# A change to a kernel

A Trainium2 kernel in raw Bass. Each change is traced through the code before it is run; then its result is given, and at the end why.

## The inputs

From the reference program:

~~~python
D_MODEL = 2048
BATCH = 1
SEQ = 256
DEPTH = 1
N_META = 16
CONV_W = D_MODEL // 2
N_CONV_GROUPS = 16
CONV_K = 3
RWKV_W = D_MODEL // 2
HEAD_N = 64
N_RWKV_HEADS = RWKV_W // HEAD_N
DECAY_LORA = 96
AAA_LORA = 96
GATE_LORA = 256
D_FF = 5632
FFN_K = 3
RMS_EPS = 1e-6
GN_EPS = 64e-5
DECAY_SCALE = math.exp(-0.5)
CONV_COLS = 3 * CONV_W
RWKV_COLS = 3 * RWKV_W + DECAY_LORA + AAA_LORA + GATE_LORA
IN_COLS = CONV_COLS + RWKV_COLS
N_MIXERS = 4
HEAD_DIM = 64
N_HEADS = D_MODEL // HEAD_DIM
N_KV_HEADS = N_HEADS // 4
GQA_GROUP = N_HEADS // N_KV_HEADS
WINDOW = 128
Q_BLOCK = 128
DIFF_HEADS = D_MODEL // (2 * HEAD_DIM)
DIFF_V_DIM = 2 * HEAD_DIM
HGRN_HEAD_DIM = 128
HGRN_HEADS = D_MODEL // HGRN_HEAD_DIM
HGRN_CHUNK = 64
IDX_HEADS = 16
IDX_DIM = 64
TOPK_MAX = 256
CONV_WIDTH = 3
NUM_BUCKETS = 32
MAX_DISTANCE = 128
N_SWA = len(range(0, DEPTH, N_MIXERS))
N_DIFF = len(range(1, DEPTH, N_MIXERS))
N_HGRN = len(range(2, DEPTH, N_MIXERS))
SWA_IN = sum(SWA_SPLITS)
def setup_inputs(seed=0):
    out = dict(first_inputs(seed))
    for name, value in second_inputs(seed + 1).items():
        if name != "x":
            out[name + "_2"] = value
    return out
def setup_inputs(seed=0):
    import zlib
    import numpy as np
    out = dict(_drawn_inputs(seed))
    spreads = {}
    factors = {'w_decay_up': 8.0, 'k_k': 7.489, 'ln_x_b': 3.223, 'swa_sinks_2': 5.346}
    for name, (base, spread) in spreads.items():
        noise = np.random.default_rng([zlib.crc32(name.encode()), seed]).standard_normal(out[name].shape)
        drawn = base * np.exp(spread * noise) if base else spread * noise
        out[name] = __import__('jax').numpy.asarray(drawn.astype(out[name].dtype))
    for name, factor in factors.items():
        out[name] = (out[name] * factor).astype(out[name].dtype)
    return out
~~~

## The kernel

This version passes the check below. Parts that the changes do not touch are left out, as marked.

~~~python
import math
from contextlib import ExitStack
import numpy as np
import concourse.bass as bass
from concourse import mybir
F32 = mybir.dt.float32
F32R = mybir.dt.float32r
ALU = mybir.AluOpType
ACT = mybir.ActivationFunctionType
P = 128
D = 2048
KT = D // P
SEQ = 256
N_META = 16
L = SEQ + N_META
D_FF = 5632
FT = D_FF // P
RW = D // 2
RT = RW // P
HEAD = 64
LORA = 96
N_HEADS = 32
# ... lines 23 to 29 left out
TU = L - SEQ
PROJECTIONS = [("w_in", 13, 8), ("w_out", 4, 8), ("gate_up", 22, 8), ("down", 4, 22),
               ("in2", 6, 8), ("out2", 4, 8), ("up2", 22, 8), ("down2", 4, 22)]
# ... lines 33 to 38 left out
RING = 4
# ... lines 40 to 49 left out
C = 64
CHUNK_LENGTHS = [64, 64, 64, 64, 16]
LEVELS = [6, 6, 6, 6, 4]
SLOTS_OF = [["gram", "turn"] + [part + str(l) for l in range(1, LEVELS[c]) for part in "PJ"] + ["update", "output"]
# ... lines 54 to 59 left out
HALVES = {"gram": 2, "turn": 2, "P1": 1, "J1": 2, "P2": 1, "J2": 2, "P3": 1, "J3": 2, "P4": 1, "J4": 2, "P5": 1,
          "J5": 2, "update": 2, "output": 1}
THIRD_HALVES = {**HALVES, "update": 1, "output": 2}
LAST_HALVES = {"gram": 2, "turn": 2, "P1": 2, "J1": 2, "J3": 2, "update": 2, "output": 1, "center": 1, "var": 2}
# ... lines 64 to 100 left out
def program(nc, d):
    with ExitStack() as ctx:
        def sem(name):
            return ctx.enter_context(nc.semaphore(name))
# ... lines 105 to 119 left out
        ident = persistent("ident", [P, P])
        ones = persistent("ones", [P, P])
        bones = persistent("bones", [P, P])
        rstd = persistent("rstd", [P, L])
        rstd_post = persistent("rstd_post", [P, L])
        LENT = base[0] - 4 * L
        sq = persistent("sq", [P, 2, L])
        sq_sum = persistent("sq_sum", [P, L])
        sq_last = persistent("sq_last", [P, 4, L])
        root = at("root", [P, L], F32, base[0] - 4 * L)
        eps = persistent("eps", [P, 1])
# ... lines 131 to 198 left out
        mixf = region("mixf", [P, KT, SEQ], 52224)
# ... lines 200 to 203 left out
        bias = region("bias", [P, N_HEADS, SEQ], 80896)
# ... lines 205 to 214 left out
            small.append(at(name, shape, F32, _o[0]))
            _o[0] += 4 * int(np.prod(shape[1:]))
        sinks, nsinks, negmax, rowsum, rdenom = small
        mix2 = region("mix2", [P, KT, SEQ], 52224)
        ps = ctx.enter_context(nc.psum_tensor("ps", [P, 8, 512], F32))
        landed = [sem(f"landed{i}") for i in range(RING)]
        high_ready, low_ready, chunk_used = sem("high_ready"), sem("low_ready"), sem("chunk_used")
        vec_landed, consts, h_again, lora_landed = sem("vec_landed"), sem("consts"), sem("h_again"), sem("lora_landed")
        h_landed = [sem(f"h_landed{i}") for i in range(8)]
        vec_rest, spare_ready = sem("vec_rest"), sem("spare_ready")
        bias_stored, bias_landed, erow_ready, sinks_landed = (sem("bias_stored"), sem("bias_landed"),
                                                              sem("erow_ready"), sem("sinks_landed"))
        bias_mm = sem("bias_mm")
# ... lines 228 to 233 stand in the diff
        cv_ready, sg_ready, av_ready, act_high, act_low = (sem("cv_ready"), sem("sg_ready"), sem("av_ready"),
                                                           sem("act_high"), sem("act_low"))
        dve_step, z_edge_zero = sem("dve_step"), sem("z_edge_zero")
        yv_ready, y_high, y_low = sem("yv_ready"), sem("y_high"), sem("y_low")
        z_ready = sem("z_ready")
        stored, second_ready = sem("stored"), sem("second_ready")
        pre_act, pre_dve, pre_pe = sem("pre_act"), sem("pre_dve"), sem("pre_pe")
        exp_ready, fac_ready, bk_ready, zeroed = sem("exp_ready"), sem("fac_ready"), sem("bk_ready"), sem("zeroed")
        gram_done, k_masked, b_masked = sem("gram_done"), sem("k_masked"), sem("b_masked")
        k_turned, am_turned, vb_turned, b_turned = (sem("k_turned"), sem("am_turned"), sem("vb_turned"),
                                                    sem("b_turned"))
        kt_ready, vb_ready, bt_ready, tn_ready, tt_ready = (sem("kt_ready"), sem("vb_ready"), sem("bt_ready"),
                                                            sem("tn_ready"), sem("tt_ready"))
# ... lines 247 to 264 left out
        for name, groups, _ in PROJECTIONS:
# ... lines 266 to 270 left out
        def over(ap, tiles):
            return ap.unsqueeze(1).broadcast_to([ap.shape[0], tiles, ap.shape[1]])
        SUMS = [("w_in", L), ("w_out", LG), ("gate_up", LG), ("down", SEQ),
                ("in2", SEQ), ("out2", SEQ), ("up2", SEQ), ("down2", SEQ)]
        SUM = {name: s for s, (name, _) in enumerate(SUMS)}
        TOKENS = dict(SUMS)
        OUTPUTS = ("w_out", "down", "out2", "down2")
        POST_GAIN = {"w_out": "g_post_mix", "down": "g_post_ffn", "out2": "norm1", "down2": "norm3"}
        WIDE = ("down", "out2", "down2")
        SQUARES = {name: KT - 2 if name in OUTPUTS else KT for name in SUM}
        SQ0 = {name: sum(SQUARES[x] for x, _ in SUMS[:s]) for name, s in SUM.items()}
        def sum_parts(name):
            n = TOKENS[name]
            if name in OUTPUTS:
                return [(0, 0, 0, n)]
            first = min(n, 512 - n)
# ... lines 287 to 292 stand in the diff
        T0 = [sum(CHUNK_LENGTHS[:c]) for c in range(N_RC)]
        LAST = N_RC - 1
        TA = T0[LAST - 1]
        TILE_HALF = [slice(0, 4), slice(4, 8)]
        def level(c, l):
            return sum(LEVELS[:c]) + l + 1
        def inner(c, l):
            return sum(LEVELS[:c]) - c + l
        def turned_level(c, l):
            return sum(LEVELS[:c]) - c + l + 1
        def not_last(c, l):
            return sum(LEVELS[:c]) - 2 * c + l
        def bank(b):
            return ps[:, b, :].rearrange("p (f t) -> p f t", f=RT)
# ... lines 307 to 311 left out
        def _(sp):
            def tiles_in(j):
                sp.dma_start(h[:, 2 * j:2 * j + 2, :], d["ht"][:, 2 * j:2 * j + 2, :]).then_inc(h_landed[j], 16)
            constants = [(ones, "ones", consts), (table, "table", consts), (onehot, "onehot", consts),
                         (maskrow, "maskrow", consts), (ident, "ident", consts), (bones, "bones", consts),
# ... lines 317 to 319 left out
            for name, groups, chunks in PROJECTIONS:
                weights = d[name]
                first = FIRST[name]
                if first == 0:
# ... lines 324 to 332 left out
                    for n in range(RING, 4 * RING):
# ... lines 334 to 338 left out
                        for dst, src, sem_of in later[0:2]:
                            sp.dma_start(dst[:], d[src]).then_inc(sem_of, 16)
# ... lines 341 to 348 left out
            for k, tiles in ((0, 4), (4, 4), (8, 4), (12, 2), (14, 2)):
                sp.wait_ge(h_ready, 16 * 3 + k + tiles)
                sp.dma_start(d["out"][:, k:k + tiles, :], h[:, k:k + tiles, TU:L]).then_inc(stored, 16)
            sp.wait_ge(stored, 16 * 5)
        @block.gpsimd
        def _(pool):
# ... lines 355 to 358 left out
            pool.memset(eps[:], RMS_EPS).then_inc(eps_ready, 1)
            pool.memset(sq_last[:, 0, 0:P], 1.0).then_inc(spare_ready, 1)
            pool.wait_ge(eps_ready, 2)
            for s, (name, n) in enumerate(SUMS):
                q0 = SQ0[name]
                def add(k, slot):
                    pool.wait_ge(sq_ready, q0 + k + 1)
                    pool.wait_ge(sq_added, q0 + k)
                    pool.tensor_tensor(sq_sum[:, 0:n], sq_sum[:, 0:n], sq[:, slot, 0:n], ALU.add).then_inc(sq_added, 1)
# ... lines 368 to 370 left out
                pool.tensor_copy(sq_sum[:, 0:n], sq[:, 0, 0:n]).then_inc(sq_added, 1)
# ... lines 372 to 375 left out
                if name == "in2":
# ... lines 377 to 379 left out
                    for i in range(N_PAIRS):
# ... lines 381 to 383 left out
                        pool.tensor_copy(sc[:, i % 2, :, QB:2 * QB + 130:QB + 129],
                                         nsinks[:, first:first + 5:4].unsqueeze(2).broadcast_to([P, 2, 2])).then_inc(sink_ready, 1)
# ... lines 386 to 402 left out
        def _(act):
            def high(n, slot):
# ... lines 405 to 409 left out
                    if n >= RING:
                        act.wait_ge(chunk_used, n - RING + 1)
                act.activation(wh[:, slot], raw[:, slot], ACT.Copy).then_inc(high_ready, 1)
            def highs(first, count, slot=0):
                if isinstance(first, int):
                    count = clamp(first, count)
                for c in range(count):
                    high(first + c, (slot + c) % RING)
            def clamp(first, count):
                return max(0, min(count, N_CHUNKS - first))
            def square(src, index, n):
                if index >= 2:
                    act.wait_ge(sq_added, index - 1)
# ... lines 423 to 433 stand in the diff
                square(h[:, k, t0:t0 + n], SQ0[name] + k, n)
            def opening(name, tile):
                first = FIRST[name]
                for c in range(8):
                    tile(2 * c)
                    tile(2 * c + 1)
                    if first:
                        if c >= 2:
                            highs(first + 2 * c, 2, 2 * c % RING)
                        continue
                    if c == 0:
                        highs(0, 2)
                    elif c < 3:
                        highs(1 + c, 1, 1 + c)
                    else:
                        highs(4 + c - 3, 1, (c - 3) % RING)
                if first:
                    highs(first + 16, 1)
                    take_root(name)
                    highs(first + 17, 2, 1)
                else:
                    highs(9, 3, 1)
                    take_root(name)
            def mix_group(name, g, src, n):
                if g == 3:
                    x = OUTPUTS.index(name)
                    for k in range(4):
# ... lines 461 to 466 left out
                        else:
                            act.activation(sq_last[:, k - 2, 0:n], ps[:, 4 + k, 0:n], ACT.Square).then_inc(last_sq, 1)
                    return
                if name in WIDE:
                    b = 4 * (g % 2)
                    act.wait_ge(chunk_used, FIRST[name] + (g + 1) * CHUNKS[name])
                    act.activation(second[:], ps[:, b:b + 4, SEQ:2 * SEQ], ACT.Copy).then_inc(second_ready, 1)
                act.wait_ge(group_read, G0[name] + g + 1)
                for k in range(4 * g, 4 * g + 4):
                    square(src[:, k, :], SQ0[name] + k, n)
                act.wait_ge(sq_ready, SQ0[name] + 4 * g + 4)
                for k in range(4 * g, 4 * g + 4):
                    act.activation(src[:, k, :], src[:, k, :], ACT.Copy, scale=vcol(POST_GAIN[name], k)).then_inc(gained, 1)
            def kept(name):
                return min(FIRST[name] + 4 * CHUNKS[name] + RING - 1, N_CHUNKS)
            def plain(name, evacuate, skipped=0, stops={}, ahead=0, late=0):
                first, per = FIRST[name], CHUNKS[name]
                for g in range(skipped, GROUPS[name]):
                    start = first + g * per + RING
                    count = clamp(start, per)
                    if g == 0:
                        start, count = start + ahead, count + late - ahead
                    if g == 1:
                        start, count = start + late, count - late
                    if name in OUTPUTS and g == GROUPS[name] - 1:
                        count = min(count, per - 1)
                        act.activation(warmed[:, 2 + OUTPUTS.index(name):3 + OUTPUTS.index(name)], eps[:], ACT.Sqrt)
                    head = min(count, 1)
                    highs(start, head, start % RING)
                    if g and g - 1 not in stops:
                        evacuate(g - 1)
                    if count - head > 8:
                        more(start + head, count - head)
                    else:
                        highs(start + head, count - head, (start + head) % RING)
# ... lines 502 to 505 left out
            def more(first, count):
                slot = first % RING
                with act.Fori(0, count // RING) as i:
                    highs(i * RING + first, RING, slot)
                highs(first + count // RING * RING, count % RING, slot)
# ... lines 511 to 513 left out
            act.activation(warmed[:, 1:2], eps[:], ACT.Sqrt)
# ... lines 515 to 521 left out
            highs(12, 8)
# ... lines 523 to 526 left out
            def rates(half):
                act.wait_ge(pre_pe, 1 + half)
                for f in range(4 * half, 4 * half + 4):
                    last = act.activation(b_[:, f], ps[:, 4 + f % 4, 0:L], ACT.Sigmoid, bias=vcol("a0", f))
                last.then_inc(pre_act, 1)
            def decay_rates(half):
                act.wait_ge(pre_pe, 3 + half)
                for f in range(4 * half, 4 * half + 4):
                    last = act.activation(sw[:, f], ps[:, f % 4, 0:L], ACT.Sigmoid, bias=vcol("w0", f))
                last.then_inc(pre_act, 1)
            def lengths(half):
                act.wait_ge(pre_pe, 5 + half)
                act.activation(rkr[:, TILE_HALF[half]], ps[:, 4:8, 0:L], ACT.Sqrt).then_inc(pre_act, 1)
            highs(20, 2)
            rates(0)
            highs(22, 3, 2)
            rates(1)
            highs(25, 3, 1)
            highs(28, 2)
            decay_rates(0)
            highs(30, 3, 2)
# ... lines 548 to 550 left out
            highs(33, 3, 1)
            highs(36, 2)
            lengths(0)
            highs(38, 3, 2)
            lengths(1)
            highs(41, 3, 1)
            def decays(c):
# ... lines 558 to 561 left out
                act.activation(pe1[:, :, 1:n + 1], cum[:, :, t0:t0 + n], ACT.Exp, scale=-DECAY_SCALE).then_inc(exp_ready, 1)
                act.activation(pinv[:, :, 0:n], cum[:, :, t0:t0 + n], ACT.Exp, scale=DECAY_SCALE).then_inc(exp_ready, 1)
            highs(44, 8)
            act.wait_ge(pre_dve, 3)
            decays(0)
            highs(52, 8)
            def refill(s):
                g = ENDED.get(s - 2)
                if g in (9, 12):
                    half = (g - 9) // 3
                    act.wait_ge(yv_ready, half + 1)
                    act.activation(ych[:, TILE_HALF[half]], bg[:], ACT.Copy).then_inc(y_high, 1)
                for n in USED[s]:
                    high(n + RING, n % RING)
            def squares_of_y(c):
# ... lines 577 to 579 left out
                act.activation(kn[:, :, t0:t0 + n], b[:, :, 0:n], ACT.Copy).then_inc(ysq_ready, 1)
            def spread_of_y(c):
                n = CHUNK_LENGTHS[c]
                act.wait_ge(spread_done, c + 1)
                act.activation(ysq[c][:, :, 0:n], bank(7)[:, :, 0:n], ACT.Sqrt, scale=1.0 / HEAD,
                               bias=gn_eps[:, 0:1]).then_inc(yroot_ready, 1)
            def gates(half):
                act.wait_ge(pre_pe, 7 + half)
                act.wait_ge(bk_ready, 2 * N_RC)
                act.activation(gate[:, TILE_HALF[half]], ps[:, 0:4, 0:LG], ACT.Copy)
                for f in range(4 * half, 4 * half + 4):
                    last = act.activation(gatew[:, f], ps[:, f % 4, 0:LG], ACT.Copy, scale=vcol("ln_w", f))
                last.then_inc(pre_act, 1)
            for c in range(N_RC):
                n, t0 = CHUNK_LENGTHS[c], T0[c]
                refill(SLOT[c, "gram"])
                if c < LAST:
                    act.wait_ge(k_turned, c + 1)
                    act.activation(kt[:], bank(6), ACT.Copy).then_inc(kt_ready, 1)
                act.wait_ge(vb_turned, c + 1)
                act.activation(vb[:], bank(4), ACT.Copy).then_inc(vb_ready, 1)
                if c < LAST:
                    act.wait_ge(b_turned, c + 1)
                    act.activation(bt[:], bank(5), ACT.Copy).then_inc(bt_ready, 1)
                refill(SLOT[c, "turn"])
                for l in range(1, LEVELS[c]):
                    act.wait_ge(q_done, inner(c, l))
                    act.activation(qb[:], bank(4), ACT.Copy).then_inc(q_ready, 1)
                    if l == 1:
                        act.wait_ge(z_done, c + 1)
                        act.activation(zb[:], bank(7), ACT.Copy).then_inc(zb_ready, 1)
# ... lines 611 to 621 left out
                act.activation(ub[:], bank(7), ACT.Copy).then_inc(u_ready, 1)
                refill(SLOT[c, "update"])
                act.wait_ge(y_done, c + 1)
                act.activation(kn[:, :, t0:t0 + n], bank(4)[:, :, 0:n], ACT.Copy).then_inc(y_ready, 1)
                refill(SLOT[c, "output"])
# ... lines 627 to 630 left out
            act.activation(yrh[:, :, 0:TA - TG], yg[:, :, 0:TA - TG], ACT.Copy).then_inc(y_high, 1)
# ... lines 632 to 636 left out
            act.activation(yrh[:, :, TA - TG:LG], yg[:, :, TA - TG:LG], ACT.Copy).then_inc(y_high, 1)
            act.dma_start(h[:], d["ht"]).then_inc(h_again, 16)
            plain("w_out", lambda g: mix_group("w_out", g, mix, LG), ahead=4, late=4)
            take_root("w_out")
# ... lines 641 to 643 left out
            def feed_forward(name, block2):
# ... lines 645 to 651 left out
                def activated(p):
                    act.wait_ge(av_ready, p + P0 + 1)
                    act.activation(acth[:, bass.ds(p * 4, 4), :], av[:], ACT.Copy).then_inc(act_high, 1)
                def low_halves(p, half):
                    act.wait_ge(chunk_used, p * 16 + (first + 8 + 8 * half))
                    act.wait_ge(group_read, p * 2 + (G0[name] + half - 1))
                    act.wait_ge(rstd_ready, SUM[name] + 1)
                    act.activation(ups[half][:], ps[:, 4 * half:4 * half + 4, SEQ:2 * SEQ], ACT.Copy).then_inc(ups_ready, 1)
                def pair(p):
                    if block2:
                        highs(p * 16 + (first + 12), 1)
                        low_halves(p, 0)
                        highs(p * 16 + (first + 13), 2, 1)
                        gated(p)
                        highs(p * 16 + (first + 15), 6, 3)
                        low_halves(p, 1)
                        highs(p * 16 + (first + 21), 3, 1)
                    else:
                        highs(p * 16 + (first + 12), 3)
                        gated(p)
                        highs(p * 16 + (first + 15), 9, 3)
                    activated(p)
                    highs(p * 16 + (first + 24), 4)
                highs(first + 19, 1, 3)
                gated(0)
                highs(first + 20, 4)
                activated(0)
                highs(first + 24, 4)
# ... lines 680 to 683 left out
            plain("down", lambda g: mix_group("down", g, mixf, SEQ), ahead=8)
            take_root("down")
            opening("in2", lambda k: residual_tile("in2", k, TU, "norm0", 16))
# ... lines 687 to 690 left out
            act.dma_start(bias[:], bias_src).then_inc(bias_landed, 16)
            highs(FIRST["in2"] + 19, 6, 3)
            act.wait_ge(v_turned, 1)
            act.activation(vt[:], ps[:, 6:8, :], ACT.Copy).then_inc(vt_ready, 1)
            highs(FIRST["in2"] + 25, 3, 1)
            def softmax_pair(i):
# ... lines 697 to 702 left out
                for e in range(2):
                    for b, cols in enumerate((slice(0, QB + 1), slice(QB + 1, SINKW))):
                        last = act.activation(pr[:, s, e, cols], sc[:, s, e, cols], ACT.Exp, scale=-1.0,
                                              bias=negmax[:, s, e, b:b + 1], accum_out=rowsum[:, s, e, b:b + 1])
                last.then_inc(p_ready, 1)
            def turn_out(i):
# ... lines 709 to 711 left out
                act.activation(pt[:, i % 2].rearrange("p t q -> p (t q)"),
                               ps[:, 6:8, :].rearrange("p b n -> p (b n)")[:, 0:6 * QB], ACT.Copy).then_inc(pt_ready, 1)
            def out_high(i):
                act.wait_ge(o_done, i + 1)
                act.activation(y2h[:, i], ps[:, 7, SEQ:2 * SEQ], ACT.Copy).then_inc(o_high, 1)
# ... lines 717 to 730 left out
            plain("out2", lambda g: mix_group("out2", g, mix2, SEQ), ahead=WOVEN_OUT)
            take_root("out2")
            opening("up2", lambda k: residual_tile("up2", k, TU, "norm2", 32))
            feed_forward("up2", True)
            plain("down2", lambda g: mix_group("down2", g, mixf, SEQ), ahead=8)
            take_root("down2")
        @block.vector
        def _(dve):
# ... lines 739 to 741 left out
                dve.tensor_tensor(wl[:, slot], raw[:, slot], wh[:, slot].bitcast(F32), ALU.subtract).then_inc(low_ready, 1)
            def lows(first, count, slot=0):
                for c in range(count):
                    low(first + c, (slot + c) % RING)
            def clamp(first, count):
                return max(0, min(count, N_CHUNKS - first))
            def more(first, count):
                slot = first % RING
                with dve.Fori(0, count // RING) as i:
                    lows(i * RING + first, RING, slot)
                lows(first + count // RING * RING, count % RING, slot)
            def inverse_root(name, dst):
                s, n = SUM[name], TOKENS[name]
# ... lines 755 to 760 stand in the diff
                high, low = x_halves(name)
                dve.scalar_tensor_tensor(low[:, k, 0:n], h[:, k, t0:t0 + n], vcol(gain, k), high[:, k, 0:n].bitcast(F32),
                                         ALU.mult, ALU.subtract).then_inc(x_low, 1)
            def opening(name, pair):
                first = FIRST[name]
                for c in range(8):
                    pair(c)
                    if first:
                        if c >= 2:
                            lows(first + 2 * c, 2, 2 * c % RING)
                        continue
                    if c == 0:
                        lows(0, 2)
# ... lines 774 to 781 left out
                inverse_root(name, rstd)
            def plain(name, evacuate, skipped=0, stops={}, middles={}, ahead=0, late=0):
                first, per = FIRST[name], CHUNKS[name]
                for g in range(skipped, GROUPS[name]):
                    start = first + g * per + RING
                    count = clamp(start, per)
                    if g == 0:
                        start, count = start + ahead, count + late - ahead
                    if g == 1:
                        start, count = start + late, count - late
                    if name in OUTPUTS and g == GROUPS[name] - 1:
                        count = min(count, per - 1)
                    head = min(count, 1)
# ... lines 795 to 797 left out
                    if count - head > 8:
                        more(start + head, count - head)
                    elif g in middles:
                        lows(start + head, 3, (start + head) % RING)
                        middles[g]()
                        lows(start + head + 3, count - head - 3, (start + head + 3) % RING)
                    else:
                        lows(start + head, count - head, (start + head) % RING)
# ... lines 806 to 809 left out
            def group_full(name, g):
                ahead = {("w_out", 0): 4, ("in2", 0): 6}.get((name, g), 0)
# ... lines 812 to 827 left out
            def z_read(g):
# ... lines 829 to 832 left out
                dve.tensor_tensor(z[:, 4 * g:4 * g + 4, 1:L + 1], ps[:, b:b + 4, 0:L], over(rstd[:, 0:L], 4),
# ... lines 834 to 867 left out
            def inverse_lengths(c, half):
# ... lines 869 to 873 left out
                dve.reciprocal(part, part).then_inc(dve_step, 1)
# ... lines 875 to 935 left out
            def conv_read(s):
                g = ENDED.get(s - 1)
                if g is None:
# ... lines 939 to 941 left out
                if part == 2:
# ... lines 943 to 945 left out
                    dve.tensor_tensor(bg[:], ps[:, 0:4, 2:LG + 2], over(rstd[:, TG:L], 4), ALU.mult).then_inc(group_read, 1)
                else:
                    if half:
                        dve.wait_ge(taps_done, half)
                    dve.tensor_tensor((hg if part else cg)[:], ps[:, 0:4, 0:LG + 2], over(rstd[:, TG - 2:L], 4),
                                      ALU.mult).then_inc(group_read, 1)
            def conv_rest(s):
                for age in range(4):
                    g = ENDED.get(s - 1 - age)
                    if g is None:
# ... lines 956 to 993 left out
            def level_matrix(c, l):
                if l == 2:
                    dve.wait_ge(tt_ready, level(c, 0))
                dve.tensor_tensor(am[l % 2][:], ga[:], over(lmask[:, l], RT), ALU.mult).then_inc(am_ready, 1)
            def bonus_keys(c):
                now = slice(1 + T0[c], 1 + T0[c] + CHUNK_LENGTHS[c])
                zr = z[:, 12:20, now]
                r_k = vec[:, VEC["r_k"]:VEC["r_k"] + RT].unsqueeze(2).broadcast_to([P, RT, CHUNK_LENGTHS[c]])
# ... lines 1002 to 1008 left out
            def inverse_spread(c, half):
                part = ysq[c][:, TILE_HALF[half], 0:CHUNK_LENGTHS[c]]
                dve.wait_ge(yroot_ready, c + 1)
                dve.reciprocal(part, part).then_inc(dve_step, 1)
# ... lines 1013 to 1031 left out
            for c in range(N_RC):
# ... lines 1033 to 1037 left out
                dve.tensor_tensor(gak[:], grams(6)[:, :, 0], over(gmask[:, 0], RT), ALU.mult)
                dve.tensor_tensor(grk[:], grams(6)[:, :, 1], over(gmask[:, 1], RT), ALU.mult).then_inc(k_masked, 1)
                dve.wait_ge(gram_done, 2 * c + 2)
                dve.tensor_tensor(am[0][:], grams(4)[:, :, 0], over(lmask[:, 0], RT), ALU.mult).then_inc(am_ready, 1)
                dve.tensor_copy(ga[:], grams(4)[:, :, 0]).then_inc(dve_step, 1)
                ga_step = steps.add()
                dve.tensor_tensor(grb[:], grams(4)[:, :, 1], over(gmask[:, 1], RT), ALU.mult).then_inc(b_masked, 1)
# ... lines 1045 to 1047 left out
                dve.tensor_tensor(tt[:], am[0][:], over(identc[:], RT), ALU.add).then_inc(tt_ready, 1)
# ... lines 1049 to 1054 left out
                dve.tensor_tensor(tn[:], bank(7), over(identc[:], RT), ALU.add).then_inc(tn_ready, 1)
# ... lines 1056 to 1100 left out
                s = SLOT[c, "output"]
                conv_read(s)
                if c < LAST:
                    dve.wait_ge(s_done, c + 1)
                    ends = pend[:, c].unsqueeze(2).broadcast_to([P, RT, C])
# ... lines 1106 to 1132 left out
            def mix_out(name, dst, n):
                def evacuate(g):
                    if g == 3:
                        for k in range(4):
                            if k < 2:
                                dve.wait_ge(sq_ready, SQ0[name] + KT - 4 + k + 1)
                            else:
                                dve.wait_ge(last_sq, 2 * OUTPUTS.index(name) + k - 1)
                            last = dve.tensor_scalar(dst[:, 4 * g + k, :], ps[:, 4 + k, 0:n], vcol(POST_GAIN[name], 4 * g + k),
                                                     None, ALU.mult)
                        last.then_inc(group_read, 1)
                        return
                    group_full(name, g)
                    if name in WIDE:
                        dve.wait_ge(second_ready, 3 * WIDE.index(name) + g + 1)
                        dve.tensor_tensor(dst[:, 4 * g:4 * g + 4, :], banks(g, 0, n), second[:], ALU.add).then_inc(group_read, 1)
                        return
# ... lines 1150 to 1160 stand in the diff
                dve.tensor_tensor(dst, dst, tiles, ALU.add).then_inc(h_ready, count)
            def residual_pairs(name, src, n, t0, gain):
                base = 16 * (XSPLIT[name] - 1)
# ... lines 1164 to 1171 stand in the diff
                    if c < 7:
                        residual(src, n, t0, 2 * c + 2, 2)
                    if c == 0:
                        lows(FIRST[name] + 3, 1, 3)
                return pair
            def convolve(dst, tile0, taps, stride, between, done=None):
                t = [0] * 4
                for j in range(4):
                    dve.tensor_scalar(dst[:, j], gt[:, j, 0:SEQ], vcol(taps, tile0 + j), None, ALU.mult).then_inc(dve_step, 1)
                    t[j] = steps.add()
                between(0)
                for tap in (1, 2):
                    if tap == 2:
                        between(1)
                    for j in range(4):
# ... lines 1187 to 1190 left out
                        if done is not None and tap == 2 and j == 3:
                            ins.then_inc(done, 1)
# ... lines 1193 to 1195 left out
            def feed_forward(name, block2):
                first = FIRST[name]
                P0 = PAIRS if block2 else 0
                n = TOKENS[name]
                def joined(p, half):
# ... lines 1201 to 1204 left out
                    dve.tensor_tensor(dst, dst, over(rstd[:, 0:SEQ], 4), ALU.mult).then_inc(dve_step, 1)
                    dve.wait_ge(dve_step, steps.add())
                def gated(p):
# ... lines 1208 to 1219 left out
                    else:
                        dve.tensor_tensor(gt[:, :, off:off + n], ps[:, 0:4, 0:n], over(rstd[:, 0:n], 4), ALU.mult).then_inc(group_read, 1)
# ... lines 1222 to 1224 left out
                def upped(p):
# ... lines 1226 to 1228 left out
                    if block2:
                        if isinstance(p, int) and p == 0:
                            dve.tensor_tensor(gt[:, :, 2:2 + SEQ], ps[:, 4:8, 0:SEQ], over(rstd[:, 0:SEQ], 4),
# ... lines 1232 to 1237 left out
                    else:
                        dve.tensor_tensor(ut[:], ps[:, 4:8, 0:SEQ], over(rstd[:, 2:2 + SEQ], 4), ALU.mult).then_inc(group_read, 1)
# ... lines 1240 to 1255 left out
                    lows(p * 16 + (first + 23), 1, 3)
                    split(p)
                    lows(p * 16 + (first + 24), 4)
                gated(0)
                lows(first + 20, 1)
                upped(0)
                lows(first + 23, 1, 3)
                split(0)
                lows(first + 24, 4)
                with dve.Fori(1, PAIRS) as p:
                    steps.enter(p, 1, per_turn)
                    pair(p)
                    steps.leave(PAIRS - 1)
# ... lines 1269 to 1275 stand in the diff
                group_full("in2", g)
                r = over(rstd[:, 0:SEQ], 4)
                if g >= 2:
                    f = 4 * g - 8
                    dve.scalar_tensor_tensor(qf[:, f:f + 1, :], ps[:, 0:1, 0:SEQ], HEAD ** -0.5, over(rstd[:, 0:SEQ], 1),
                                             ALU.mult, ALU.mult).then_inc(q_first, 1)
                    ins = dve.scalar_tensor_tensor(qf[:, f + 1:f + 4, :], ps[:, 1:4, 0:SEQ], HEAD ** -0.5,
                                                   over(rstd[:, 0:SEQ], 3), ALU.mult, ALU.mult)
                else:
                    ins = dve.tensor_tensor((vf if g else kf)[:], banks(g, 0, SEQ), r, ALU.mult)
                ins.then_inc(group_read, 1)
            evacuate_in2(0)
            lows(FIRST["in2"] + 17, 4, 1)
# ... lines 1289 to 1292 left out
            def scores(i):
# ... lines 1294 to 1297 left out
                for e in range(2):
                    rev = bias[:, head(i, e), ::-1]
# ... lines 1300 to 1305 left out
            def normalise(i):
# ... lines 1307 to 1310 left out
                dve.reciprocal(rdenom[:, s], rowsum[:, s]).then_inc(sum_ready, 1)
# ... lines 1312 to 1326 left out
                        dve.wait_ge(bias_landed, 16)
                        dve.wait_ge(nsinks_ready, 1)
                    if i % 4 == 0:
                        dve.wait_ge(group_read, G0["in2"] + 3 + i // 4)
                    scores(i)
                    if i == 0:
                        lows(FIRST["in2"] + 25, 3, 1)
                if i:
                    for n in WEAVE_USED[i - 1][1]:
                        low(n + RING, n % RING)
                if i < N_PAIRS:
                    normalise(i)
                for n in WEAVE_USED[i][0]:
                    low(n + RING, n % RING)
# ... lines 1341 to 1357 stand in the diff
                per = CHUNKS[name]
                chunks_of(name, g * per + FIRST[name], (FIRST[name] + parity * per) % RING, parity, moving, n,
                          range(per), before)
            def last_group(name, moving, n):
                per = CHUNKS[name]
                n0 = FIRST[name] + 3 * per
                pe.wait_ge(group_read, G0[name] + 2)
                for c in range(per):
                    pe.wait_ge(low_ready, n0 + c + 1)
                    slot = (n0 + c) % RING
                    order = [(kk, m) for kk in range(2) for m in range(4)]
                    if c == per - 1:
                        order = [(kk, m) for m in range(4) for kk in range(2)]
# ... lines 1371 to 1381 left out
            def chunks_of(name, n0, slot0, parity, moving, n, rows, before=None):
                per = CHUNKS[name]
                for c in rows:
                    pe.wait_ge(low_ready, n0 + (c - rows[0] + 1))
                    slot = (slot0 + c - rows[0]) % RING
                    for kk in range(2):
                        k = 2 * c + kk
                        if before:
                            before(k)
                        hi, lo = moving(k)
                        for m in range(4):
                            out = ps[:, 4 * parity + m, 0:n]
                            w_high, w_low = wh[:, slot, kk, m * P:(m + 1) * P], wl[:, slot, kk, m * P:(m + 1) * P]
                            if lo is None:
                                pe.matmul(ps[:, 4 * parity + m, :], w_high, hi.rearrange("p s n -> p (s n)"),
                                          start=(k == 0), stop=False)
                                last = pe.matmul(out, w_low, hi[:, 0], start=False, stop=(k == 2 * per - 1))
                                continue
                            pe.matmul(out, w_high, hi, start=(k == 0), stop=False)
# ... lines 1401 to 1427 stand in the diff
                    group(name, parity, parity, moving, n, None if parity else before)
                pe.wait_ge(group_read, G0[name] + 1)
                group(name, 2, 0, moving, n)
                last_group(name, halves, n)
                square_sum(name)
            def open_two(name, moving, n):
                for x, (g, c) in enumerate(TWO):
                    at_chunk = FIRST[name] + x
                    chunks_of(name, at_chunk, at_chunk % RING, g, moving[g], n[g], range(c, c + 1),
                              None if g else tile_ready(name))
                    if (g, c) == (0, 7):
                        square_sum(name)
            def x_of(n):
                return lambda k: (xh[:, k, 0:n], xl[:, k, 0:n])
            def tile_ready(name):
                return lambda k: pe.wait_ge(x_low, 16 * XSPLIT[name] + k + 1)
            pe.wait_ge(spare_ready, 1)
            for _ in range(20):
                pe.matmul(ps[:, 7, 0:P], sq_last[:, 0, 0:P], sq_last[:, 0, 0:P], start=True, stop=True)
# ... lines 1447 to 1532 left out
            def heads(b, terms, done, n=C, rows=C):
# ... lines 1534 to 1538 left out
                last.then_inc(done, 1)
# ... lines 1540 to 1549 left out
            def over_heads(b, lhs, rhs, c, done):
# ... lines 1551 to 1554 left out
                last.then_inc(done, 1)
# ... lines 1556 to 1572 left out
            def finish(c, name):
# ... lines 1574 to 1583 left out
                if c == LAST and name in ("P2", "P3"):
                    gates(("P2", "P3").index(name))
                fill(SLOT[c, name])
            for c in range(N_RC):
# ... lines 1588 to 1648 left out
                finish(c, "output")
# ... lines 1650 to 1655 left out
            chunks_of("w_out", FIRST["w_out"] + 4, 0, 1, y_of, LG, range(0, 4))
            pe.wait_ge(y_low, 4)
            chunks_of("w_out", FIRST["w_out"] + 8, 0, 0, y_of, LG, range(4, 8))
            chunks_of("w_out", FIRST["w_out"] + 12, 0, 1, y_of, LG, range(4, 8))
            pe.wait_ge(group_read, G0["w_out"] + 1)
            group("w_out", 2, 0, y_of, LG)
            last_group("w_out", y_of, LG)
            square_sum("w_out")
            def feed_forward(name):
                n = TOKENS[name]
# ... lines 1666 to 1680 left out
            def down(name, p0):
# ... lines 1682 to 1684 left out
            down("down", 0)
# ... lines 1686 to 1692 left out
            for kb in range(2):
                for g2 in range(4):
                    last = pe.transpose(ps[:, 6 + kb, P * g2:P * (g2 + 1)], vf[:, g2, QB * kb:QB * (kb + 1)], ident[:])
            last.then_inc(v_turned, 1)
            def fill_attention(part):
                for x in part:
# ... lines 1699 to 1706 left out
                    else:
                        k = x - 48
                        if k == 0:
                            pe.wait_ge(group_read, G0["out2"])
# ... lines 1711 to 1735 left out
            def turn(i):
# ... lines 1737 to 1742 left out
                for e in range(2):
                    for t, col in enumerate((0, QB + 1, 2 * QB + 1)):
                        x = 3 * e + t
                        last = pe.transpose(ps[:, 6 + x // 4, QB * (x % 4):QB * (x % 4 + 1)], pr[:, i % 2, e, col:col + QB], ident[:])
# ... lines 1747 to 1769 left out
            n0 = FIRST["out2"] + WOVEN_OUT
            chunks_of("out2", n0, n0 % RING, 0, lambda k: (yy[:, k], None), SEQ, range(WOVEN_OUT, 8),
                      lambda k: pe.wait_ge(o_low, k + 1))
            pe.wait_ge(o_low, N_PAIRS)
            group("out2", 1, 1, lambda k: (yy[:, k], None), SEQ)
            pe.wait_ge(group_read, G0["out2"] + 1)
            group("out2", 2, 0, lambda k: (yy[:, k], None), SEQ)
            last_group("out2", lambda k: (yy[:, k, 0], yy[:, k, 1]), SEQ)
            square_sum("out2")
            feed_forward("up2")
            down("down2", PAIRS)
# ... lines 1781 to 1793 left out
def _constants():
    i = np.arange(P)
    same_head = (i[:, None] // C == i[None, :] // C).astype(np.float32)
    src, dst = i[:, None] % C, i[None, :] % C
# ... lines 1798 to 1804 left out
    reset = np.ones((P, L))
# ... lines 1806 to 1812 left out
    maskrow = np.broadcast_to(np.where(ok, 0.0, MASKED), (32, 384))
    return {"ident": np.eye(P), "ones": np.ones((P, P)), "bones": same_head, "lmask": lmask, "gmask": gmask,
            "identc": identc, "center": center, "reset": reset, "onehot": onehot, "maskrow": maskrow}
_OUT = (P, KT, SEQ)
def kernel(**inputs):
# ... lines 1818 to 1829 left out
    gate_up = np.stack([gate.reshape(D, -1, 512), up.reshape(D, -1, 512)], axis=2).reshape(D, -1)
    up2 = a["ffn_w_up_2"][0].reshape(D, 2, -1, 512).transpose(0, 2, 1, 3).reshape(D, -1)
    heads = a["swa_w_in_2"][0][:, :D].reshape(D, 4, 2, 4, HEAD).transpose(0, 1, 3, 2, 4).reshape(D, D)
    in2 = np.concatenate([a["swa_w_in_2"][0][:, D:], heads], axis=1)
    out2 = a["swa_w_out_2"][0].reshape(4, 2, 4, HEAD, D).transpose(0, 2, 1, 3, 4).reshape(D, D)
# ... lines 1835 to 1840 left out
    w_out = _chunks(a["w_out"])
    w_out = w_out[np.r_[0:4, 8:12, 4:8, 12:32]]
    arrays = {
        "ht": hidden.T.reshape(KT, P, L).transpose(1, 0, 2),
        "w_in": _chunks(np.concatenate(columns, axis=1)), "w_out": w_out, "gate_up": opened(_chunks(gate_up)),
        "down": _chunks(a["w_down"]), "in2": opened(_chunks(in2)), "out2": _chunks(out2), "up2": opened(_chunks(up2)),
        "down2": _chunks(a["ffn_w_down_2"][0]),
        "vec": np.concatenate([_features(v) for v in vectors], axis=1),
        "wdu": a["w_decay_up"], "aup": a["a_up"], "gup": a["g_up"].reshape(2, P, RW).transpose(1, 0, 2),
        "table": a["rel_bias_table_2"], "sinks": np.broadcast_to(a["swa_sinks_2"][0], (P, N_HEADS)),
# ... lines 1851 to 1861 left out
    return np.ascontiguousarray(out.transpose(1, 0, 2).reshape(D, SEQ).T)[None]
~~~

## The check

Each version is built for the chip and then run in the instruction-level simulator with its race detector on. The run must end, and the outputs must be finite and agree with the reference within bounds. A version can fail by a data race, a semaphore race, a deadlock, NaN or inf, wrong values, a read of memory that it has not written, or a refusal by the build. The simulator fills memory that was never written with NaN and refuses most reads of bytes that still belong to an earlier tile.

## Change 1, to the kernel above

~~~diff
--- before.py
+++ after.py
@@ -228,6 +228,7 @@
         x_high, x_low, h_ready = sem("x_high"), sem("x_low"), sem("h_ready")
         sq_ready, sq_added = sem("sq_ready"), sem("sq_added")
         last_sq, gained, eps_ready = sem("last_sq"), sem("gained"), sem("eps_ready")
+        column_ready, row_done, row_again = sem("column_ready"), sem("row_done"), sem("row_again")
         tile_done = sem("tile_done")
         ss_done, root_ready, rstd_ready = sem("ss_done"), sem("root_ready"), sem("rstd_ready")
         group_read = sem("group_read")
@@ -287,6 +288,9 @@
             return [(0, n, 0, first)] + ([(1, n, first, n - first)] if first < n else [])
         def x_halves(name):
             return (x2[:, :, 0], x2[:, :, 1]) if name == "up2" else (xh, xl)
+        def token_parts(name):
+            return [(0, 0, P), (1, P, P)] + [(2, 2 * P, TOKENS[name] - 2 * P)] * (TOKENS[name] > 2 * P)
+        root_column, inverse_column = root[:, 0:3], root[:, 4:7]
         XSPLIT = {"w_in": 0, "gate_up": 1, "in2": 2, "up2": 3}
         PAIRS = D_FF // 512
         N_RC = len(CHUNK_LENGTHS)
@@ -423,11 +427,19 @@
                 act.activation(sq[:, index % 2, 0:n], src, ACT.Square).then_inc(sq_ready, 1)
             def take_root(name):
                 act.wait_ge(ss_done, SUM[name] + 1)
+                if name in OUTPUTS:
+                    n = TOKENS[name]
+                    for b, _, m in token_parts(name)[1:]:
+                        b0 = 0 if b == 1 else b
+                        last = act.activation(root_column[0:m, b0:b + 1], ps[0:m, b0:b + 1, 0], ACT.Sqrt, scale=1.0 / D, bias=eps[0:m, 0:1])
+                    last.then_inc(root_ready, 1)
+                    highs(kept(name), 1, kept(name) % RING)
+                    act.wait_ge(row_again, OUTPUTS.index(name) + 1)
+                    act.activation(rstd_post[:, 0:n], ps[:, 2, 0:n], ACT.Copy).then_inc(rstd_ready, 1)
+                    return
                 for b, col, t, n in sum_parts(name):
                     last = act.activation(root[:, t:t + n], ps[:, b, col:col + n], ACT.Sqrt, scale=1.0 / D, bias=eps[:, 0:1])
                 last.then_inc(root_ready, 1)
-                if name in OUTPUTS:
-                    highs(kept(name), 1, kept(name) % RING)
             def x_tile(name, k, t0, gain):
                 n = TOKENS[name]
                 act.activation(x_halves(name)[0][:, k, 0:n], h[:, k, t0:t0 + n], ACT.Copy, scale=vcol(gain, k)).then_inc(x_high, 1)
@@ -755,6 +767,13 @@
                 dve.wait_ge(root_ready, s + 1)
                 dve.reciprocal(dst[:, 0:n], root[:, 0:n]).then_inc(rstd_ready, 1)
                 dve.wait_ge(rstd_ready, s + 1)
+            def inverse_column_of(name):
+                dve.wait_ge(root_ready, SUM[name] + 1)
+                for b, _, m in token_parts(name)[1:]:
+                    b0 = 0 if b == 1 else b
+                    last = dve.reciprocal(inverse_column[0:m, b0:b + 1], root_column[0:m, b0:b + 1])
+                last.then_inc(column_ready, 1)
+                dve.wait_ge(row_done, OUTPUTS.index(name) + 1)
             def x_low_tile(name, k, t0, gain):
                 n = TOKENS[name]
                 dve.wait_ge(x_high, 16 * XSPLIT[name] + k + 1)
@@ -1150,11 +1169,11 @@
                     dve.tensor_copy(dst[:, 4 * g:4 * g + 4, :], banks(g, 0, n)).then_inc(group_read, 1)
                 return evacuate
             plain("w_out", mix_out("w_out", mix, LG), ahead=4, late=4)
-            inverse_root("w_out", rstd_post)
+            inverse_column_of("w_out")
             dve.wait_ge(group_read, G0["gate_up"])
             dve.wait_ge(h_again, 16)
-            def residual(src, n, t0, k, count):
-                tiles, row = src[:, k:k + count, 0:n], over(rstd_post[:, 0:n], count)
+            def residual(src, n, t0, k, count, row=None):
+                tiles, row = src[:, k:k + count, 0:n], over(rstd_post[:, 0:n] if row is None else row, count)
                 dve.tensor_tensor(tiles, tiles, row, ALU.mult).then_inc(dve_step, 1)
                 dve.wait_ge(dve_step, steps.add())
                 dst = h[:, k:k + count, t0:t0 + n]
@@ -1164,8 +1183,9 @@
                 def pair(c):
                     if c == 0:
                         dve.wait_ge(gained, 3 * base // 4 + 12)
-                        residual(src, n, t0, 0, 1)
-                        residual(src, n, t0, 1, 1)
+                        residual(src, n, t0, 0, 1, ps[:, 3, 0:n])
+                        residual(src, n, t0, 1, 1, ps[:, 3, 0:n])
+                        dve.wait_ge(rstd_ready, 2 * XSPLIT[name])
                     for k in (2 * c, 2 * c + 1):
                         dve.wait_ge(h_ready, base + k + 1)
                         x_low_tile(name, k, t0, gain)
@@ -1269,7 +1289,7 @@
             opening("gate_up", residual_pairs("gate_up", mix, LG, TG, "g_pre_ffn"))
             feed_forward("gate_up", False)
             plain("down", mix_out("down", mixf, SEQ), ahead=8)
-            inverse_root("down", rstd_post)
+            inverse_column_of("down")
             dve.wait_ge(group_read, G0["in2"])
             opening("in2", residual_pairs("in2", mixf, SEQ, TU, "norm0"))
             def evacuate_in2(g):
@@ -1341,17 +1361,17 @@
             for n in WEAVE_USED[-1][1]:
                 low(n + RING, n % RING)
             plain("out2", mix_out("out2", mix2, SEQ), ahead=WOVEN_OUT)
-            inverse_root("out2", rstd_post)
+            inverse_column_of("out2")
             dve.wait_ge(group_read, G0["up2"])
             opening("up2", residual_pairs("up2", mix2, SEQ, TU, "norm2"))
             dve.memset(gt[:, :, 0:2], 0.0)
             feed_forward("up2", True)
             plain("down2", mix_out("down2", mixf, SEQ), ahead=8)
-            inverse_root("down2", rstd_post)
+            inverse_column_of("down2")
             dve.wait_ge(group_read, G0["down2"] + 4)
             dve.wait_ge(gained, 48)
             for k, count in ((0, 4), (4, 4), (8, 4), (12, 2), (14, 2)):
-                residual(mixf, SEQ, TU, k, count)
+                residual(mixf, SEQ, TU, k, count, ps[:, 3, 0:SEQ])
         @block.tensor
         def _(pe):
             def group(name, g, parity, moving, n, before=None):
@@ -1401,27 +1421,37 @@
                             pe.matmul(out, w_high, lo, start=False, stop=False)
                             last = pe.matmul(out, w_low, hi, start=False, stop=(k == 2 * per - 1))
                     last.then_inc(chunk_used, 1)
-            def spare(count):
+            def spare(b, count):
                 for _ in range(count):
-                    pe.matmul(ps[:, 1, 0:P], ones[:], ones[:], start=True, stop=True)
+                    pe.matmul(ps[:, b, 3 * P:4 * P], ones[:], ones[:], start=True, stop=True)
             def square_sum(name):
                 output = name in OUTPUTS
                 if output:
                     pe.wait_ge(group_read, G0[name] + 3)
                 if output:
-                    n, x = TOKENS[name], OUTPUTS.index(name)
+                    x = OUTPUTS.index(name)
                     for k in range(2):
                         pe.wait_ge(last_sq, 2 * x + k + 1)
-                        pe.matmul(ps[:, 0, 0:n], ones[:], sq_last[:, k, 0:n], start=(k == 0), stop=False)
+                        for b, t, m in token_parts(name):
+                            pe.matmul(ps[0:m, b, 0:1], sq_last[:, k, t:t + m], ones[:, 0:1], start=(k == 0), stop=False)
                     pe.wait_ge(sq_added, SQ0[name] + SQUARES[name])
-                    last = pe.matmul(ps[:, 0, 0:n], ones[:], sq_sum[:, 0:n], start=False, stop=True)
+                    for b, t, m in token_parts(name):
+                        last = pe.matmul(ps[0:m, b, 0:1], sq_sum[:, t:t + m], ones[:, 0:1], start=False, stop=True)
                 else:
                     pe.wait_ge(sq_added, SQ0[name] + SQUARES[name])
                     for b, col, t, n in sum_parts(name):
                         last = pe.matmul(ps[:, b, col:col + n], ones[:], sq_sum[:, t:t + n], start=True, stop=True)
                 last.then_inc(ss_done, 1)
-                if output and name != "down2":
-                    spare(20)
+                if output:
+                    spare(3, 3)
+                    pe.wait_ge(column_ready, OUTPUTS.index(name) + 1)
+                    for row_bank, done in ((3, row_done), (2, row_again)):
+                        for b, t, m in token_parts(name):
+                            last = pe.matmul(ps[:, row_bank, t:t + m], inverse_column[0:m, b:b + 1].broadcast_to([m, P]),
+                                             ident[0:m, 0:m], start=True, stop=True)
+                        last.then_inc(done, 1)
+                    if name != "down2":
+                        spare(1, 7)
             def whole(name, moving, halves, n, before):
                 for parity in range(2):
                     pe.wait_ge(group_read, G0[name] + parity - 1)
~~~

### Trace

1. Hunks in order.
- Semaphores `column_ready`, `row_done`, `row_again` are added.
- `token_parts` splits tokens into columns in banks 0, 1, 2. `root_column` is root[:,0:3] and `inverse_column` is root[:,4:7].
- ACT `take_root`: outputs take the root of a column, then copy bank 2 into `rstd_post`.
- DVE: `inverse_column_of` replaces `inverse_root(..., rstd_post)` four times.
- `residual` gains `row`. `pair(0)` and the final loop read ps[:,3], and `pair(0)` adds a wait on `rstd_ready`.
- PE: `spare` takes a bank. `square_sum` makes columns in banks 0..2, then rows in banks 3 and 2.

2. Shapes. Is LG above 256? `gt[:, :, off:off + n]` is fed with n=LG and `rstd[:, 2:2 + SEQ]` follows, which points to LG=258. Then w_out has parts (0,0,128), (1,128,128), (2,256,2); the other outputs have the first two. The ACT loop takes `[1:]`. With b=1, b0=0, it reads ps[0:128, 0:2, 0] into root_column[0:128, 0:2]. With b=2 it reads ps[0:2, 2:3, 0] into root_column[0:2, 2:3]. All three columns are covered, and for 256 tokens one instruction covers both.

3. Column arithmetic. `pe.matmul(ps[0:m, b, 0:1], sq_last[:, k, t:t + m], ones[:, 0:1], ...)` gives, by lhsT.T @ rhs, an [m,1] sum over 128 features. k=0 starts, k=1 adds, and `sq_sum` adds and stops. Do interleaved groups clear each other's bits? Each part has its own bank, and the Trainium skill (PSUM) limits the clearing by a first matmul to the bank holding the output. The three open groups stay separate, so the sums are right.

4. Row arithmetic. The stationary operand is `inverse_column[0:m, b:b + 1].broadcast_to([m, P])`, the moving one `ident[0:m, 0:m]`. out[i,j] = inv[j], in columns t..t+m of the row bank. Three starting matmuls share one bank at disjoint columns 0:128, 128:256, 256:258. A start clears bits and not data, and none accumulates, so all 258 values survive. The reciprocal never writes rows 2..127 of inverse column 2, but m=2 restricts the read to 0:2. The zero step lies along the free dimension and dim 0 still steps one row.

5. Are banks 0..3 free when the columns are written? `pe.wait_ge(group_read, G0[name] + 3)` stands for group 2 evacuated from banks 0..3. For wide outputs ACT's copy to `second` precedes that DVE add through `second_ready`. Group 3 lies in banks 4..7, which nothing new touches.

6. Collisions in the new sequence. After `ss_done`, ACT reads banks 0..2 while PE runs `spare(3, 3)` in bank 3, columns 384:512. Different banks. The rows wait for `column_ready`, after DVE's reciprocal, which waits for `root_ready`; hence ACT's reads are over before bank 2 is written by the second row and bank 1 by `spare(1, 7)`. DVE starts reading bank 3 at `row_done`, when PE has moved to bank 2. ACT reads bank 2 at `row_again`, with PE in bank 1. No engine pair shares a bank.

7. Could the next projection's group 0 overwrite banks 2 and 3 while they are being read? Its first matmul has `tile_ready`: x_low >= 16*XSPLIT+k+1. DVE issues x_low tile 0 after both ps[:,3] multiplies, each closed by `dve.wait_ge(dve_step, steps.add())`, and after `dve.wait_ge(rstd_ready, 2 * XSPLIT[name])`. The order of `rstd_ready` is w_in 1, w_out 2, gate_up 3, down 4, in2 5, out2 6, up2 7, down2 8. Thresholds are 2, 4, 6, exactly ACT's copies. So both reads precede PE's first write. After down2 no PE work reuses the banks.

8. `rstd_ready` now has increments from DVE and ACT. Could they swap? DVE's third increment follows its wait for 2. ACT's fourth follows ss_done of down, which follows matmuls fed by values scaled with gate_up's rstd. The sequence is a single chain. `inverse_root` in the openings still waits s+1 with the same counts.

9. The removed DVE writes of `rstd_post`: is every reader covered? Tiles 0 and 1 take bank 3. Tile 2 onward in `pair` runs after the `rstd_ready` wait. The final loop passes `ps[:, 3, 0:SEQ]` throughout, so the eighth increment needs no waiter. The old readers of `rstd_post` ended before the next output's ss_done, so ACT's overwrite is ordered.

10. Memory of root. Its address is `base[0] - 4 * L` after `sq_last`, apparently the fourth slot of `sq_last`. Printed users of `sq_last` touch slots 0 and 1 (`k - 2` for k=2,3). The next opening's Sqrt overwrites columns 4:7, which PE reads for both rows; ACT has waited for `row_again` by then. DVE's read of root_column is before `column_ready`. That closes both hazards.

11. Deadlock? ACT's Sqrt and `root_ready` come first, then `highs(kept(name), 1, ...)`. Chunk n = FIRST+4*CHUNKS+3 needs chunk_used >= FIRST+4*CHUNKS, reached before the sums; for down2 `clamp` gives 0. DVE waits root_ready, then row_done; PE waits column_ready; ACT waits row_again. Values are index+1 for 1..4, with one increment per output each. No cycle.

12. Operands. DVE's multiply has one PSUM input and SBUF output, within the one-PSUM-input rule. ACT reads PSUM and writes SBUF. Is `ident` loaded for PE? It is one of `consts`, and PE's waits on that semaphore are left out. The default dtype of `persistent` is not printed either; `ones` already paired with these square tiles in a matmul, and `ident` already serves transposes of attention data.

13. Weighing. No printed line gives a fault. The riskiest access is ACT's late read of bank 2 against the next group 0, closed by the `rstd_ready` wait ahead of x_low tile 0. Residual doubt lies in the one-column fp32 matmuls, the zero-step stationary operand and the unprinted opening code. The forecast is that the version passes.

Verdict before the run: it passes the check (chance of passing: 86 in 100).

### Result

The version passed the check. It also gave the right result on a Trainium2 chip.

## Why change 1 passed

A near version failed with a data race:

~~~text
PsumBankConflict: PSUM bank conflict (core 0): DVE READ(ps) and the earlier Activation READ(ps) both use PSUM bank 3, partitions 0-31, and nothing orders them: the earlier instruction is Activation instruction #323 and engine DVE is only synchronized with Activation instructions through #321.
Prior Instruction I-1528 : ACT Activation wait:S[row_done]>=1 out=[dt.float32@rstd_post_set:[[272, 128], [1, 258]]] in=[dt.float32@ps_set+1536:[[4096, 128], [1, 258]], 0, 1, 0] func=ActivationFunctionType.Copy  update:S[rstd_ready]++1
[cut]
~~~

From that version to this one:

~~~diff
--- before.py
+++ after.py
@@ -229,5 +229,5 @@
         sq_ready, sq_added = sem("sq_ready"), sem("sq_added")
         last_sq, gained, eps_ready = sem("last_sq"), sem("gained"), sem("eps_ready")
-        column_ready, row_done = sem("column_ready"), sem("row_done")
+        column_ready, row_done, row_again = sem("column_ready"), sem("row_done"), sem("row_again")
         tile_done = sem("tile_done")
         ss_done, root_ready, rstd_ready = sem("ss_done"), sem("root_ready"), sem("rstd_ready")
@@ -435,6 +435,6 @@
                     last.then_inc(root_ready, 1)
                     highs(kept(name), 1, kept(name) % RING)
-                    act.wait_ge(row_done, OUTPUTS.index(name) + 1)
-                    act.activation(rstd_post[:, 0:n], ps[:, 3, 0:n], ACT.Copy).then_inc(rstd_ready, 1)
+                    act.wait_ge(row_again, OUTPUTS.index(name) + 1)
+                    act.activation(rstd_post[:, 0:n], ps[:, 2, 0:n], ACT.Copy).then_inc(rstd_ready, 1)
                     return
                 for b, col, t, n in sum_parts(name):
@@ -1446,10 +1446,11 @@
                     spare(3, 3)
                     pe.wait_ge(column_ready, OUTPUTS.index(name) + 1)
-                    for b, t, m in token_parts(name):
-                        last = pe.matmul(ps[:, 3, t:t + m], inverse_column[0:m, b:b + 1].broadcast_to([m, P]), ident[0:m, 0:m],
-                                         start=True, stop=True)
-                    last.then_inc(row_done, 1)
+                    for row_bank, done in ((3, row_done), (2, row_again)):
+                        for b, t, m in token_parts(name):
+                            last = pe.matmul(ps[:, row_bank, t:t + m], inverse_column[0:m, b:b + 1].broadcast_to([m, P]),
+                                             ident[0:m, 0:m], start=True, stop=True)
+                        last.then_inc(done, 1)
                     if name != "down2":
-                        spare(2, 9)
+                        spare(1, 7)
             def whole(name, moving, halves, n, before):
                 for parity in range(2):
~~~

The tightest place is the moment when the inverse row sits in PSUM and two engines need it at once: DVE for the residual of tiles 0 and 1, ACT for the copy into `rstd_post`. The near version sent both to bank 3. ACT waited only for `row_done` and read `ps[:, 3, 0:n]`, while DVE read `ps[:, 3, 0:n]` after the same wait. The message names the pair: a DVE read and an earlier Activation read, both in bank 3, with nothing ordering them. The Trainium skill's PSUM page counts read against read as a collision when two engines use one bank and quadrant.

Here PE makes the row twice: `for row_bank, done in ((3, row_done), (2, row_again))`. DVE reads bank 3 and ACT reads bank 2 after `row_again`. PE then goes to bank 1 through `spare(1, 7)`, where the near version's `spare(2, 9)` would have met ACT's read of bank 2 (that mix was not run). The next group 0 writes banks 0 to 3 only once `x_low` rises, which DVE raises after both bank 3 products and after `dve.wait_ge(rstd_ready, 2 * XSPLIT[name])`, so ACT's copy is done. The chip gave the right result as well.

The trace in hindsight. The forecast was right. Step 6 decided it by placing DVE in bank 3, ACT in bank 2 and PE in bank 1, and step 7 closed the reuse by the next group with the thresholds 2, 4 and 6. The message's `[1, 258]` confirms LG = 258, which step 2 had inferred. Step 12 rested on left-out lines for PE's wait on `consts` and for the default dtype, and step 10 inferred the place of `root` and saw only the printed users of `sq_last`. The build, the simulator pass and the right chip result settle the doubts about one-column matmuls and the zero-step stationary operand.

To carry over. When a result in PSUM gains a second reader on another engine, check reader against reader by bank and quadrant. Follow where the producing engine writes next, and find the wait that holds back the next group until both readers are done.
